# A change to a kernel

A Trainium2 kernel in raw Bass. Each change is traced through the code before it is run; then its result is given, and at the end why.

## The inputs

From the reference program:

~~~python
D_MODEL = 1024
BATCH = 1
SEQ = 512
DEPTH = 1
DEC_BATCH = 8
DEC_SEQ = 4
PAST_LEN = 2048
PAGE_SIZE = 128
HEAD_DIM = 64
NSA_HEADS = 8
NSA_KV_HEADS = 2
NSA_REP = NSA_HEADS // NSA_KV_HEADS
CMP_STRIDE = 16
CMP_BLOCK = 2 * CMP_STRIDE
CMP_HIDDEN = 2 * HEAD_DIM
SEL_BLOCK = 64
SEL_TOPN = 16
NSA_WINDOW = 512
NSA_QBLOCK = 64
DIL_HEADS = 4
DIL_CONFIGS = ((128, 1), (512, 4), (2048, 16))
N_DIL = 3
DIL_QBLOCK = 128
ROPE_THETA = 500000.0
ROPE_DIM = HEAD_DIM // 4
N_GROUPS = 4
EXPERTS_PER_GROUP = 8
N_EXPERTS = N_GROUPS * EXPERTS_PER_GROUP
EXPERT_TOPK = 2
EXPERT_FF = 256
MOE_BLOCK = 128
RMS_EPS = 1e-6
NSA_Q_DIM = NSA_HEADS * HEAD_DIM
NSA_KV_DIM = NSA_KV_HEADS * HEAD_DIM
DIL_DIM = DIL_HEADS * HEAD_DIM
SPLIT_POINTS = (NSA_Q_DIM,
                NSA_Q_DIM + 6 * NSA_KV_DIM,
                NSA_Q_DIM + 6 * NSA_KV_DIM + 3 * NSA_HEADS,
                NSA_Q_DIM + 6 * NSA_KV_DIM + 3 * NSA_HEADS + 3 * N_DIL * DIL_DIM)
~~~

The reference program's inputs, by name, type and shape:

~~~text
x_prompt: float32 [1, 512, 1024]
x_sample: float32 [8, 4, 1024]
cache_nsa_paged: float32 [1, 160, 128, 4, 2, 64]
cache_nsa_win: float32 [1, 8, 512, 2, 2, 64]
cache_dil_w128: float32 [1, 8, 128, 2, 4, 64]
cache_dil_w512: float32 [1, 8, 512, 2, 4, 64]
cache_dil_w2048: float32 [1, 8, 2048, 2, 4, 64]
page_table: int32 [8, 16]
norm_mix: float32 [1, 1024]
w_in: float32 [1, 1024, 5656]
cmp_pe_k: float32 [1, 32, 64]
cmp_w1_k: float32 [1, 2048, 128]
cmp_w2_k: float32 [1, 128, 64]
cmp_pe_v: float32 [1, 32, 64]
cmp_w1_v: float32 [1, 2048, 128]
cmp_w2_v: float32 [1, 128, 64]
w_branch_nsa: float32 [1, 512, 1024]
w_branch_dil: float32 [1, 256, 1024]
w_out: float32 [1, 1024, 1024]
norm_ffn: float32 [1, 1024]
router_grp_w: float32 [1, 1024, 4]
router_grp_b: float32 [1, 4]
router_exp_w: float32 [1, 1024, 32]
router_exp_b: float32 [1, 32]
expert_w_up: float32 [1, 32, 1024, 512]
expert_w_down: float32 [1, 32, 256, 1024]
norm_final: float32 [1024]
~~~

## The kernel

This version passes the check below. Parts that the changes do not touch are left out, as marked.

~~~python
import concourse.bass as bass
from concourse import mybir
from contextlib import ExitStack
import numpy as np
F32, I32, BF16 = mybir.dt.float32, mybir.dt.int32, mybir.dt.bfloat16
ALU, ACT, AX = mybir.AluOpType, mybir.ActivationFunctionType, mybir.AxisListType
P = 128
D = 1024
KD = D // P
TP, BS, SS = 512, 8, 4
TS = BS * SS
T = TP + TS
NT = TP // P
ROWS = [P] * NT + [TS]
HD, NH, KVH, REP = 64, 8, 2, 4
DH = 4
# ... lines 17 to 20 left out
QD, KVD, GD, DD = NH * HD, KVH * HD, 3 * NH, DH * HD
C_KV = QD
C_GATE = QD + 6 * KVD
C_DIL = C_GATE + GD
C_MRG = C_DIL + 9 * DD
C_KC, C_VC, C_KS, C_VS, C_KW, C_VW = (C_KV + i * KVD for i in range(6))
WCH = C_MRG // 11
WINDOWS = (128, 512, 2048)
# ... lines 29 to 32 left out
NG, EPG, NE, FF = 4, 8, 32, 256
BLK = 64
PER_TURN = 4
NOBODY = 1 << 12
MAXOVER = (2 * T - 1) // BLK
MAXBLK = NE + MAXOVER
MINTURNS = NE // PER_TURN
MAXTURNS = -(-MAXBLK // PER_TURN)
MAXBLK = MAXTURNS * PER_TURN
MAXOVER = MAXBLK - NE
RING = 3
FIXED = NE // 2 - 2
SLOTS = MAXBLK * BLK
SCALE = HD ** -0.5
# ... lines 47 to 53 stand in the diff
    _c += _n
K_WIDTH = _c
R_AT, _c = {}, 0
for _name, _n in (("g_order", NG), ("e_order", EPG), ("is_token", NT + 1), ("token_id", 4 * (NT + 1)), ("ones", P), ("earlier", P),
                  ("e_before", NE * NE), ("block_no", MAXOVER), ("e_no", NE), ("e_slot", NE), ("over_slot", NE),
                  ("limits", 8), ("block_from", MAXBLK + 1), ("place", BLK)):
    R_AT[_name] = (_c, _n)
    _c += _n
R_WIDTH = _c
def col_q(g):
    return C_DIL + g * 3 * DD
CREDIT = 1
# ... lines 66 to 68 left out
    def __init__(self, eng, sem, base=None):
        self.eng, self.sem, self.base, self.n = eng, sem, base, 0
# ... lines 71 to 88 left out
def bc(ap, axis, shape):
    return ap.unsqueeze(axis).to_broadcast(shape)
class Program:
# ... lines 92 to 94 left out
        self.used = []
    def sb(self, ctx, name, shape, dt=F32):
        return ctx.enter_context(self.nc.sbuf_tensor(name, shape, dt))
    def place_at(self, name, shape, dt=F32, skip=0):
        return self.nc.alloc_sbuf_tensor_at(name, shape, dt, offset=-(-self.nc.sbuf_base // 32) * 32 + skip)
    def parts_place(self, name, shape, skip=0):
        return self.place_at(name, shape, F32R, skip)
    def ps(self, ctx, name, shape):
        return ctx.enter_context(self.nc.psum_tensor(name, shape, F32))
    def sem(self, name):
        self.used.append(self.nc.alloc_semaphore(name=name))
        return self.used[-1]
    def clear_semaphores(self):
        self.nc.clear_and_free_semaphores(self.used)
        self.used = []
# ... lines 110 to 209 left out
    def project(self, hT, hT_rest, hS, w, wu, wr, s_w, rows, tables_loaded):
# ... lines 211 to 214 left out
        with ExitStack() as s:
# ... lines 216 to 223 left out
            with nc.Block() as block:
# ... lines 225 to 263 left out
                def copies(eng, which, copy, done, u, k):
                    for t in range(NT + 1):
                        n = 5 * u + t
                        if n % 2 == which:
                            eng.wait_ge(s_mm[u], (NT + 1) * k + t + 1 + CREDIT)
                            if t < NT:
                                copy(rows[:, t, bass.ds((2 * k + u) * WCH, WCH)], acc[:, n % 8, 0:WCH]).then_inc(done, 1)
# ... lines 271 to 304 left out
    def finish_rows(self, rows, qrot, src, kcT, vc, hT, hT_rest, sg):
# ... lines 306 to 308 left out
        with ExitStack() as s:
# ... lines 310 to 316 left out
            s_gt = self.lsem("gates_ready")
# ... lines 318 to 329 left out
            with nc.Block() as block:
                @block.sync
                def _(sp):
# ... lines 333 to 336 left out
                    for t in range(NT):
                        for kg in range(4):
                            c = C_KC + kg * HD
                            sp.dma_start(src[8 * t:8 * t + 8, kg], rows[:, t, c:c + HD]).then_inc(s_src, 16)
                    next_merge_w((3, 4))
                    sp.wait_ge(s_gt, NT + 1 + CREDIT)
                    def put(dst, src):
                        self.n_rows_out += 1
                        sp.dma_start(dst, src).then_inc(self.s_rows_out, 16)
# ... lines 346 to 393 left out
                def _(act):
# ... lines 395 to 403 left out
                    for t in range(NT + 1):
                        act.copy(qrot[:ROWS[t], t, :], rows[:ROWS[t], t, 0:QD]).then_inc(s_qc, 1)
                    for t in range(NT + 1):
                        g = rows[:ROWS[t], t, C_GATE:C_DIL]
                        act.activation(g, g, ACT.Sigmoid).then_inc(s_gt, 1)
# ... lines 409 to 476 left out
    def move_cache(self, sp, src, dst, b):
        src, dst = self.i[src][0], self.o[dst][0]
        w, row = src.shape[1], int(np.prod(src.shape[2:]))
# ... lines 480 to 485 left out
    def first_loads(self, rows, gain, w):
# ... lines 487 to 495 left out
        with nc.Block() as block:
# ... lines 497 to 501 left out
            def _(act):
                act.dma_start(gain, self.i["norm_mix"][0].partition_broadcast(P)).then_inc(s_gain, 16)
                act.dma_start(self.ident[:, :], self.c["ident"]).then_inc(s_id, 16)
# ... lines 505 to 508 left out
        def load_tables(sp):
# ... lines 510 to 517 left out
            for g in range(2):
                sp.dma_start(self.w2k[:, g, g * HD:(g + 1) * HD], self.i["cmp_w2_k"][0]).then_inc(s_c, 16)
# ... lines 520 to 554 left out
        def cast_masks(pool):
            pool.wait_ge(s_id, 16)
            pool.wait_ge(s_m, 16)
            pool.tensor_copy(self.ident_b[:, :], self.ident[:, :]).then_inc(s_cast, 1)
# ... lines 559 to 564 left out
    def k(self, name, parts=P):
        a, n = K_AT[name]
        return self.ks[:parts, a:a + n]
# ... lines 568 to 582 left out
    def compress_pe(self, pe, b, src, call, src_ready, beside=None):
# ... lines 584 to 651 left out
    def prompt_nsa(self, rows, qrot, kcT, vc, spare, oT):
# ... lines 653 to 662 left out
        with ExitStack() as s:
# ... lines 664 to 683 left out
            s_z = self.sem("pn_zeroed")
# ... lines 685 to 691 left out
            s_cp = self.sem("pn_cmp_probs_ready")
# ... lines 693 to 701 left out
            s_pv = self.sem("pn_pv_done")
            s_o = self.sem("pn_o_written")
            s_dc = self.sem("pn_dve_chain")
            with nc.Block() as block:
                @block.tensor
                def _(pe):
# ... lines 708 to 749 left out
                    def compressed_turned():
                        pe.wait_ge(s_cp, 1)
# ... lines 752 to 774 left out
                    def values(k):
# ... lines 776 to 796 left out
                        ins.then_inc(s_pv, 1)
# ... lines 798 to 815 left out
                def _(sp):
                    sp.dma_start(self.ks[:, :], self.c["sample"]).then_inc(s_ks, 16)
                    sp.wait_ge(s_z, 1)
# ... lines 819 to 826 left out
                def _(pool):
                    pool.memset(vcz[:, :, :], 0.0).then_inc(s_z, 1)
                    pool.memset(cx[:, :, :], 0.0).then_inc(s_z, 1)
                    for k in range(N):
# ... lines 831 to 833 left out
                        pool.tensor_tensor(part, part, bc(st[:, k % 8, 3, :], 2, [P, 2, n]), ALU.mult).then_inc(s_sc, 1)
                @block.scalar
                def _(act):
# ... lines 837 to 846 left out
                    def copy_pT(k):
                        n = step(k)[3]
                        act.wait_ge(s_t[1], k + 1)
                        if k >= 2:
                            act.wait_ge(s_pv, k - 1)
                        act.copy(pT[:, k % 2, 1, 0:n], PT[:, 1, 0:n]).then_inc(s_pc[1], 1)
                    def copy_q(c):
                        act.wait_ge(s_qt, c + 1)
                        act.copy(qT[:, c, 1, :], q_place[c][:, 1, :]).then_inc(s_qc[1], 1)
# ... lines 856 to 866 left out
                    for k in range(-4, N):
# ... lines 868 to 875 left out
                        if k == 1:
                            act.wait_ge(s_ct, 1)
                            act.copy(pcT[:, 1], PT[:, 1, :].rearrange("p (c r) -> p c r", c=PAIRS)).then_inc(s_cc[1], 1)
                @block.vector
                def _(dve):
# ... lines 881 to 887 left out
                    def weights(k):
                        c, i, j, n = step(k)
                        at = C_GATE + 6 * c + 1 + j
# ... lines 891 to 893 left out
                        dve.tensor_tensor(weight, weight, rows[:, i, at:at + 4:3], ALU.mult).then_inc(s_co, 1)
                    def copy_pT(k):
                        n = step(k)[3]
                        dve.wait_ge(s_t[0], k + 1)
                        if k >= 2:
                            dve.wait_ge(s_pv, k - 1)
# ... lines 900 to 905 left out
                    def copy_o(u):
                        c, i, j, n = step(2 * u)
                        dve.wait_ge(s_pv, 2 * u + 2)
# ... lines 909 to 915 left out
                    def compressed_probs():
# ... lines 917 to 921 left out
                        for hh in range(2):
                            at = C_GATE + 3 * hh
# ... lines 924 to 926 left out
                        dve.tensor_tensor(part, part, bc(cst[:, 1], 3, [P, 2, PAIRS * NT, NC]), ALU.mult).then_inc(s_cp, 1)
# ... lines 928 to 940 left out
                    dve.wait_ge(s_z, 2)
# ... lines 942 to 958 left out
    def prompt_dilated(self, rows, spare, oT):
# ... lines 960 to 970 left out
        with ExitStack() as s:
# ... lines 972 to 993 left out
            s_pv = self.sem("pd_pv_done")
# ... lines 995 to 997 left out
            with nc.Block() as block:
# ... lines 999 to 1008 left out
                def _(pool):
                    for k in range(N):
# ... lines 1011 to 1013 left out
                        pool.tensor_tensor(part, part, bc(st[:, k // 3 % 4, 4, g, :], 2, [P, 2, n]), ALU.mult).then_inc(s_sc, 1)
                @block.tensor
                def _(pe):
                    def turn(c, g, qk, out):
                        at = col_q(g) + qk * DD + c * P
# ... lines 1019 to 1052 left out
                    def values(k):
# ... lines 1054 to 1065 left out
                        ins.then_inc(s_pv, 1)
# ... lines 1067 to 1079 left out
                def _(act):
# ... lines 1081 to 1094 left out
                    def copy_pT(k):
                        n = step(k)[4]
                        act.wait_ge(s_t[1], k + 1)
                        if k >= 2:
                            act.wait_ge(s_pv, k - 1)
                        act.copy(pT[:, k % 2, 1, 0:n], PT[:, 1, 0:n]).then_inc(s_pc[1], 1)
                    for g in range(3):
                        act.wait_ge(s_qk, 2 * g + 2)
                        act.copy(kT[:, 0, g, :], first[g][1]).then_inc(s_qc[1], 1)
                    for k in range(-6, N):
# ... lines 1105 to 1110 left out
                        if 1 <= k < 4:
                            act.wait_ge(s_qk, 6 + 2 * k)
                            act.copy(kT[:, 1, k - 1, :], PT[:, 1, :]).then_inc(s_qc[1], 1)
                @block.vector
                def _(dve):
                    link = Link(dve, s_dc)
                    def maxima(k):
                        c, i, g, kb, n = step(k)
                        at = k // 3 % 4
                        dve.wait_ge(s_s, k + 1)
                        link(dve.tensor_reduce(st[:, at, 0, g, :], S[k % 2][:, :, 0:n], AX.X, ALU.max))
                        dve.tensor_scalar(st[:, at, 1, g, :], st[:, at, 0, g, :], -SCALE, None, ALU.mult).then_inc(s_nm, 1)
                    def max_differences(u):
                        link(dve.tensor_reduce(zs[:, 0, :], st[:, u % 4, 0].rearrange("p g h -> p h g"), AX.X, ALU.max))
                        dve.tensor_tensor(st[:, u % 4, 3], st[:, u % 4, 0], bc(zs[:, 0, :], 1, [P, 3, 2]), ALU.subtract).then_inc(s_df, 1)
                    def weights(u):
# ... lines 1127 to 1132 left out
                        dve.tensor_tensor(weight, factor, bc(zs[:, 1, :], 1, [P, 3, 2]), ALU.mult).then_inc(s_co, 1)
                    def copy_pT(k):
                        n = step(k)[4]
                        dve.wait_ge(s_t[0], k + 1)
                        if k >= 2:
                            dve.wait_ge(s_pv, k - 1)
                        dve.tensor_copy(pT[:, k % 2, 0, 0:n], PT[:, 0, 0:n]).then_inc(s_pc[0], 1)
                    def copy_o(u):
                        c, i = divmod(u, NT)
                        dve.wait_ge(s_pv, 3 * u + 3)
                        dve.tensor_copy(oT[:, QD // P + c, i * P:(i + 1) * P], O[u % 2]).then_inc(s_o, 1)
# ... lines 1144 to 1159 left out
                        if k > 0 and k % 3 == 0:
                            copy_o(k // 3 - 1)
                        if 1 <= k < 4:
                            dve.wait_ge(s_qk, 6 + 2 * k - 1)
                            dve.tensor_copy(qT[:, 1, k - 1, :], PT[:, 0, :]).then_inc(s_qc[0], 1)
                    copy_o(N // 3 - 1)
    def dilated_buffers(self):
        at = (self.nc.sbuf_top - 4 * 4 * SS * 2 * DD) // 32 * 32
        self.sd_kv1 = self.nc.alloc_sbuf_tensor_at("sd_kv1", [P, 4, SS, 2 * DD], F32, offset=at)
        self.sn_raw_at = at - 4 * STRIDE // 2 * 4 * KVD
# ... lines 1170 to 1269 stand in the diff
                        c = col_q(g) + 2 * DD
                        pool.tensor_copy(self.vnew[:, 2 * KVD + g * DD:2 * KVD + (g + 1) * DD],
                                         rows[:TS, t, c:c + DD]).then_inc(s_vn, 1)
# ... lines 1273 to 1285 stand in the diff
            qTz = self.sb(s, "sd_qTz", [P, 4, SS, P])
            e = self.sb(s, "sd_scores", [P, 480])
            ew = self.sb(s, "sd_scores_win", [P, 544])
            pT0 = self.sb(s, "sd_pT0", [P, P])
            pTz = self.sb(s, "sd_pTz", [P, 2, SS, P])
            pTn = self.sb(s, "sd_pTn", [TS, 4, P])
            pTw = self.sb(s, "sd_pTw", [P, 512])
            st = self.sb(s, "sd_stats", [P, 8])
            od = self.sb(s, "sd_o", [P, DD])
            Sd = self.ps(s, "sd_Sd", [P, 512])
# ... lines 1296 to 1299 left out
            Sn = Op[:, DD + KVD:DD + KVD + TS]
# ... lines 1301 to 1310 left out
            s_pv = {kind: self.lsem(f"sd_pv_{kind}_done") for kind in ("g1", "g2", "w", "g0")}
# ... lines 1312 to 1314 left out
            s_dc = self.lsem("sd_dve_chain")
            GROUPS = [("g1", 0, 4), ("g1", 1, 4), ("g2", 0, 4), ("g2", 1, 4), ("w", 0, 4), ("g0", 0, 2)]
            def k_block(b, m, a):
                kind, ch, _ = GROUPS[m]
                if kind == "w":
                    return kvw[:, b, a, 0:KVD]
                if kind == "g0":
                    return kv0[:, b, a * P:(a + 1) * P]
                return (kv1 if kind == "g1" else kv2)[:, b, a, ch * P:(ch + 1) * P]
            self.credit()
# ... lines 1325 to 1346 stand in the diff
                    pool.nop(nofuse=True)
                    self.gather_half(pool, 0)
                    pool.wait_ge(s_pv["g1"], 2 + CREDIT)
                    pool.nop(nofuse=True)
                    for g in range(1, RAW):
                        self.gather_half(pool, g)
                @block.tensor
                def _(pe):
                    quarter = [slice(32 * b, 32 * b + 32) for b in range(4)]
                    with pe.Fori(0, 2) as i:
                        def trans(m):
                            kind, ch, n = GROUPS[m]
                            if ch == 0:
                                pe.wait_ge(self.s_sd[kind], 64 * i + 64)
                            for b in range(4):
                                if m > 0:
                                    pe.wait_ge(s_ev[b % 2], 12 * i + 2 * m + b // 2 - 1 + CREDIT)
                                for a in range(n):
                                    ins = pe.transpose(tp[b][:, a * P:(a + 1) * P], k_block(b, m, a), self.ident[:, :])
                                ins.then_inc(s_tp, 1)
                        def score(m):
                            kind, ch, _ = GROUPS[m]
# ... lines 1369 to 1410 left out
                        pe.transpose(tq[0:TS, 3 * P:4 * P], ew[:, 512:544], self.ident[:, :]).then_inc(s_tp2, 1)
                        pe.wait_ge(s_pt, 5 * i + 5 + CREDIT)
                        for g, kv in enumerate((kv1, kv2)):
# ... lines 1414 to 1417 left out
                            ins.then_inc(s_pv[f"g{g + 1}"], 1)
                        for b, r0 in enumerate(quarter):
                            ins = pe.matmul(Op[r0, 0:DD], pT0[:, r0], kv0[:, b, DD:2 * DD], start=False, stop=False)
                        ins.then_inc(s_pv["g0"], 1)
# ... lines 1422 to 1431 left out
                        ins.then_inc(s_pv["w"], 1)
# ... lines 1433 to 1437 left out
                def copies(eng, copy, which, i):
                    for m in range(6):
# ... lines 1440 to 1444 left out
                        for b in (which, which + 2):
                            eng.wait_ge(s_tp, 24 * i + 4 * m + b + 1 + CREDIT)
                            copy(kT[:, m % 2, b, 0:w], tp[b][:, 0:w]).then_inc(s_ev[which], 1)
                @block.scalar
                def _(act):
                    with act.Fori(0, 2) as i:
# ... lines 1451 to 1456 left out
                        act.copy(pTw[:, :], tp[1][:, :]).then_inc(s_pt, 1)
                        act.wait_ge(s_tp2, 3 * i + 3 + CREDIT)
                        act.copy(pTn[:, :, :], tq[0:TS, :].rearrange("p (a r) -> p a r", a=4)).then_inc(s_pt, 1)
                @block.vector
                def _(dve):
                    with dve.Fori(0, 2) as i:
# ... lines 1463 to 1482 left out
                        dve.tensor_reduce(st[:, 1:2], ew[:, :], AX.X, ALU.max).then_inc(s_sm, 1)
# ... lines 1484 to 1491 left out
                        dve.wait_ge(s_pv["w"], i + 1 + CREDIT)
# ... lines 1493 to 1495 left out
                        dve.tensor_tensor(od[:, :].rearrange("p (h d) -> p h d", h=DH), od[:, :].rearrange("p (h d) -> p h d", h=DH),
                                          bc(k("hm_d"), 2, [P, DH, HD]), ALU.mult).then_inc(s_om, 1)
# ... lines 1498 to 1506 left out
    def sample_nsa(self, oT):
# ... lines 1508 to 1515 left out
        def add(kind, n, h, j=-1):
# ... lines 1517 to 1534 left out
        for kind, n, h, j in units[:last_tail]:
# ... lines 1536 to 1563 left out
        with ExitStack() as s:
# ... lines 1565 to 1596 left out
            s_sa, s_sd = self.sem("sn_scores_by_act"), self.sem("sn_scores_by_dve")
            s_v = self.sem("sn_v_copied")
# ... lines 1599 to 1605 left out
            with self.nc.Block() as block:
                @block.gpsimd
                def _(pool):
                    for g in range(RAW, 2 * BS):
# ... lines 1610 to 1614 left out
                        pool.wait_ge(s_v, g - RAW + 1)
# ... lines 1616 to 1618 left out
                def _(pe):
# ... lines 1620 to 1622 left out
                    def transposes(u):
# ... lines 1624 to 1633 left out
                        else:
                            pe.wait_ge(s_ex, n + 1)
                            r = pair_rows(n)
                            ident = self.ident[r, r]
                        for bank in range(2):
# ... lines 1639 to 1650 left out
                            else:
                                src = arr[:, x_units_to(u) % 2, bank].rearrange("c p d -> c (p d)")
# ... lines 1653 to 1670 left out
                    def scores(u):
                        _, n, h, _ = units[u]
                        pe.wait_ge(s_sd, 2 * n + h)
# ... lines 1674 to 1700 left out
                    def values(p):
                        misc_read_to("values", p)
                        pe.wait_ge(s_v, 4 * p + 4)
# ... lines 1704 to 1769 left out
                def _(act):
                    def copies(u):
                        kind, n, h, _ = units[u]
                        a = tp[2 * (u % 2):2 * (u % 2) + 2]
                        if kind in "kv":
                            x_free(act, u)
                            for bank in range(2):
                                act.wait_ge(s_tp, 2 * u + 1 + bank)
# ... lines 1778 to 1781 left out
                        if kind == "s":
                            if n > 0:
                                act.wait_ge(s_mm, products_to(place["s", n - 1, h]))
                            act.copy(kT[:, 8 * h + 4:8 * h + 8, :], a[1][:, :].rearrange("p (j c) -> p j c", j=4)).then_inc(s_ea, 2)
# ... lines 1786 to 1788 left out
                        if kind == "p":
                            act.copy(pT[:, 8:16, :], a[1][:, :].rearrange("p (j c) -> p j c", j=8)).then_inc(s_ea, 2)
                        else:
                            act.copy(pTn[:, :], a[1][0:TS, 0:64]).then_inc(s_ea, 2)
# ... lines 1793 to 1797 left out
                    def scores_out(u):
# ... lines 1799 to 1802 left out
                        act.copy(S[half_row(n), (8 * h + 4) * P:(8 * h + 8) * P], ss[half_row(n + 1), :]).then_inc(s_sa, 1)
                    def value_copy(n, h):
# ... lines 1805 to 1808 left out
                        act.copy(vs[:, n % 4, HP * h:HP * h + HP, :], raw[:, g % RAW, :, 3 * KVD:4 * KVD]).then_inc(s_v, 1)
# ... lines 1810 to 1817 left out
                    for kv in range(2):
                        act.copy(w1u[:, kv], self.w1[:, kv]).then_inc(s_wu, 1)
# ... lines 1820 to 1840 left out
                def _(dve):
# ... lines 1842 to 1857 left out
                    def copies(u):
                        kind, n, h, _ = units[u]
                        a = tp[2 * (u % 2):2 * (u % 2) + 2]
                        if kind in "kv":
                            x = xT[:, x_units_to(u) % XR]
                            for bank in range(2):
                                dve.wait_ge(s_ea, 2 * u + 1 + bank)
# ... lines 1865 to 1880 left out
                    def scores_out(u):
# ... lines 1882 to 1885 left out
                        dve.tensor_copy(S[half_row(n), 8 * h * P:(8 * h + 4) * P], ss[half_row(n), :]).then_inc(s_sd, 1)
# ... lines 1887 to 2014 left out
    def mix_places(self):
        at = -(-self.nc.sbuf_base // 32) * 32
        places = []
        for name, shape in (("mx_w", [P, 6, D]), ("mx_gates", [P, 2, KD, T]), ("mx_products", [P, 2, T])):
# ... lines 2019 to 2029 left out
    def mix(self, oT, x2, gain, places, wu, wd, h2T, h2, sq, lg):
# ... lines 2031 to 2037 left out
        with ExitStack() as s:
# ... lines 2039 to 2046 left out
            s_p = [self.sem(f"mx_{name}_summed") for name in ("nsa", "dil")]
            s_r = [self.sem(f"mx_{name}_gated") for name in ("nsa", "dil")]
            s_v = self.sem("mx_mixed")
# ... lines 2050 to 2067 left out
            def turned(t, half):
                return ps[:, 4 + 2 * (t % 2) + half, :].rearrange("p (a r) -> p a r", a=4)
            with nc.Block() as block:
# ... lines 2071 to 2175 left out
                def _(act):
                    def rms(t):
                        n = ROWS[t]
                        act.wait_ge(s_xr, min(2 * t + 2, LAST + 1))
                        if t == 0:
                            act.wait_ge(s_v, KD)
# ... lines 2182 to 2187 left out
                    def copy_hT(t):
                        n = ROWS[t]
                        act.wait_ge(s_tp, 2 * t + 2)
                        act.copy(h2T[:, 4:8, t * P:t * P + n], turned(t, 1)[:, :, :n]).then_inc(s_ev[1], 1)
# ... lines 2192 to 2199 left out
                def _(dve):
                    link = Link(dve, s_dve)
                    for m in range(KD):
                        if m % HK == 0:
                            dve.wait_ge(s_g[m // HK], 32)
                        if m > 0:
                            dve.wait_ge(s_v, m)
# ... lines 2207 to 2213 left out
                        dve.tensor_tensor(mixT[:, m, :], pr[:, 0, :], pr[:, 1, :], ALU.add).then_inc(s_v, 1)
# ... lines 2215 to 2233 left out
                    def copy_hT(t):
                        n = ROWS[t]
                        dve.wait_ge(s_tp, 2 * t + 1)
                        dve.tensor_copy(h2T[:, 0:4, t * P:t * P + n], turned(t, 0)[:, :, :n]).then_inc(s_ev[0], 1)
                    dve.wait_ge(s_x, 16 * (NT + 1))
                    dve.wait_ge(s_gain, 16)
                    for t in range(NT):
# ... lines 2241 to 2244 left out
                        if t == 0:
                            dve.wait_ge(s_v, KD)
# ... lines 2247 to 2254 left out
    def route_tiles(self, s, lg):
        NTT = NT + 1
        L = NG + NE
        def sb(name, shape, dt=F32):
            return self.sb(s, "rt_" + name, shape, dt)
# ... lines 2260 to 2268 left out
        both = sb("both", [P, NTT, NE], BF16)
        cnt = sb("count", [P, NE])
        nb = sb("blocks", [P, NE])
        before = sb("before", [P, NE * NE])
# ... lines 2273 to 2289 left out
        tn = sb("turns_n", [1, 1])
        return lg, gx, sc, gc, gh, ge, e8, ec, eh, oh, both, cnt, nb, sq, lm, ge2, bo, bn, po, wid, st, fs, en, posn, over, df, be, bf, tf, tn
    def route(self, tiles, wt, blk, turns):
# ... lines 2293 to 2296 left out
        with ExitStack() as s:
            wr, bias = self.wr, self.router_bias
            lg, gx, sc, gc, gh, ge, e8, ec, eh, oh, both, cnt, nb, sq, lm, ge2, bo, bn, po, wid, st, fs, en, posn, over, df, be, bf, tf, tn = tiles
# ... lines 2300 to 2310 left out
            with nc.Block() as block:
# ... lines 2312 to 2334 left out
                def _(dve):
                    link = Link(dve, s_d)
                    tt, ts, red = dve.tensor_tensor, dve.tensor_scalar, dve.tensor_reduce
# ... lines 2338 to 2346 left out
                    tt(gx[:, :, :], g, bc(sc[:, 0, :], 2, [P, NTT, NG]), ALU.subtract).then_inc(s_sub, 1)
# ... lines 2348 to 2353 left out
                    tt(sc[:, 5, :], sc[:, 2, :], sc[:, 1, :], ALU.subtract).then_inc(s_sub, 1)
# ... lines 2355 to 2359 left out
                    tt(both[:, :, :], posn[:, :, :], bc(r("is_token"), 2, [P, NTT, NE]), ALU.mult).then_inc(s_oh, 1)
# ... lines 2361 to 2404 left out
    def experts(self, wu, wd, aT, blk, turns):
# ... lines 2406 to 2408 left out
        with ExitStack() as s:
# ... lines 2410 to 2441 left out
            with nc.Block() as block:
# ... lines 2443 to 2582 left out
                def _(act):
# ... lines 2584 to 2587 left out
                    def copy_h(pair):
                        p, q, k, slot, use = pair
                        act.wait_ge(s_th[q], k + 1 + CREDIT)
                        act.copy(hT[:, q, 4:8, :], half_h[1]).then_inc(s_ha, 1)
                    def copy_act(pair):
                        p, q, k, slot, use = pair
                        act.wait_ge(s_ta, p + 1 + CREDIT)
                        act.copy(aT[:, q, :, :], tq[:, 0:2 * P].rearrange("p (a r) -> p a r", a=2)).then_inc(s_at, 1)
                    def copy_y(pair):
# ... lines 2597 to 2599 left out
                        act.copy(ys[:, q, 0:512], dn_ps[:, 0, :]).then_inc(s_ya, 1)
# ... lines 2601 to 2621 left out
                def _(dve):
                    def gate(pair):
# ... lines 2624 to 2709 left out
def shape_constants():
# ... lines 2711 to 2720 left out
    def put(name, parts):
        a, n = MASK_AT[name]
        masks[:, a:a + n] = np.concatenate(parts, 1)
    put("causal", [causal])
    put("dil0", [np.where(k >= q, 0, NEG), causal])
    for g, dil in ((1, 4), (2, 16)):
        same = np.where((q - k) % dil == 0, 0, NEG)
        put(f"dil{g}", [same] * (NT - 1) + [np.minimum(same, causal)])
    end = np.arange(32)[None, :] * STRIDE + CBLK - 1
    put("cmp", [np.where(end <= t * P + q, 0, NEG) for t in range(NT)])
    return {"route": route_constants(), "sample": sample_constants(), "cos_sin": cs, "masks": masks, "ident": np.eye(P, dtype=np.float32)}
def sample_constants():
    out = np.zeros((P, K_WIDTH), np.float32)
    def put(name, a):
        c, n = K_AT[name]
        out[:a.shape[0], c:c + n] = a.reshape(a.shape[0], n)
    r = np.arange(P)
    seq, low = r // 32, r % 32
    g, step, rep = low // 16, low // 4 % 4, low % 4
    step_d, head_d, used = low // 4, low % 4, low < 16
    step_d = np.where(used, step_d, 0)
    put("hm", (g * REP + rep)[:, None] == np.arange(NH)[None])
    put("hm_d", (head_d[:, None] == np.arange(DH)[None]) & used[:, None])
    tok = seq * SS + step
    tok_d = seq * SS + step_d
    put("row_tok", tok[:, None] == np.arange(16)[None])
    put("row_tok_d", (tok_d[:, None] == np.arange(16)[None]) & used[:, None])
# ... lines 2748 to 2754 stand in the diff
    new = np.arange(TS)[None, None, :]
    own = new // SS == tl * 4 + seq[:, None, None]
    put("new_mask", np.where(own & (new % SS <= step[:, None, None]), 0, NEG))
    dm = np.zeros((P, 2, 480))
    dm[:, :, 0:P] = np.where(np.arange(P)[None, None] >= step_d[:, None, None], 0, NEG)
    dm[:, :, 3 * P:3 * P + TS] = np.where(own & (new % SS <= step_d[:, None, None]), 0, NEG)
    for j in (1, 2):
        dm[:, :, 3 * P + j * TS:3 * P + (j + 1) * TS] = np.where(own & (new % SS == step_d[:, None, None]), 0, NEG)
    put("dil_mask", dm)
    put("win_mask", np.where(np.arange(4)[None] > step[:, None], 0, NEG))
    put("chunk_in_page", 2 * (r % 8)[:, None] + np.arange(2)[None])
    return out
def route_constants():
    out = np.zeros((P, R_WIDTH), np.float32)
    def put(name, a):
        c, n = R_AT[name]
        out[:, c:c + n] = a
    r = np.arange(P)[:, None]
    put("g_order", NG - np.arange(NG)[None])
    put("e_order", EPG - np.arange(EPG)[None])
# ... lines 2775 to 2789 left out
def decoder_layer(nc, ins, consts, outs):
    with ExitStack() as ctx:
# ... lines 2792 to 2799 left out
        p.ident = p.sb(ctx, "ident", [P, P])
# ... lines 2801 to 2809 left out
        sample_place = p.sb(sample, "sample_place", [P, max(2 * KD * WCH, K_WIDTH + 4 * P + 8 * TS + 4 * KVD + 3 * DD)])
        at = 0
        def place_for(width, parts=P):
            nonlocal at
            at += width
            return sample_place[0:parts, at - width:at]
        p.ks = place_for(K_WIDTH)
        p.qT_nsa = place_for(4 * P).rearrange("p (t j r) -> p t j r", t=2, j=2)
        p.newkT = place_for(8 * TS).rearrange("p (c t) -> p c t", c=8)
        p.vnew = place_for(2 * KVD + 3 * DD, TS)
        p.o_win = place_for(2 * KVD).rearrange("p (t c) -> p t c", t=2)
        p.gate_rows = p.sb(sample, "gate_rows", [P, 2, 3])
        p.page_rows = p.sb(sample, "page_rows", [P, 3, BS], I32)
        p.w1_rest = p.parts_place("cmp_w1_rest", [P, 2, 16, P])
        p.w1 = p.sb(sample, "cmp_w1", [P, 2, 16, P])
        p.w2k = p.sb(sample, "cmp_w2_k", [P, 2, P])
        p.w2v = p.sb(sample, "cmp_w2_v", [P, HD])
        p.peT = p.sb(sample, "cmp_peT", [P, 2, 16])
# ... lines 2828 to 2833 stand in the diff
        p.cs = p.sb(rows_life, "cos_sin", [P, NT + 1, 2, HALF])
        rows_as_parts = p.parts_place("rows_as_parts", [P, NT + 1, C_MRG])
        rows = p.sb(rows_life, "rows", [P, NT + 1, C_MRG])
        p.x_src = [ins["x_prompt"][0, t * P:(t + 1) * P, :] for t in range(NT)]
        p.x_src.append(ins["x_sample"].rearrange("b s d -> (b s) d"))
        QR = (NT + 1) * QD
        w_upper = p.parts_place("w_in_upper", [P, 2, KD, WCH])
        p.merge_w_upper = p.parts_place("merge_w_upper", [P, MERGE_RING, KD, P], skip=4 * QR)
        place = p.sb(rows_life, "qrot_and_spare", [P, QR + NT * (QD + DD)])
        qrot = place[:, 0:QR].rearrange("p (t c) -> p t c", c=QD)
        spare = place[:, QR:QR + NT * (QD + DD)]
        kcT = p.sb(rows_life, "prompt_kcT", [P, NCH_P - 1])
        vc = p.sb(rows_life, "prompt_vc", [NCH_P - 1, KVD])
        with ExitStack() as source:
            rest_place = p.parts_place("w_in_rest", [P, 2 * KD - NT - 1, WCH])
            hS = p.place_at("hT_sample", [P, KD, TS], skip=4 * (2 * KD - NT - 1) * WCH)
            pc_src = p.sb(source, "prompt_cmp_source", [NCH_P, 4, STRIDE, HD])
# ... lines 2851 to 2888 left out
        with ExitStack() as s:
# ... lines 2890 to 2894 left out
            at = (nc.sbuf_top - up - down) // 32 * 32
# ... lines 2896 to 2919 left out
    arrays, ins, consts, outs = {}, {}, {}, {}
# ... lines 2921 to 2923 left out
        ins[name] = nc.dram_tensor(f"in_{name}", a.shape, mybir.dt.from_np(a.dtype), kind="ExternalInput").ap()
# ... lines 2925 to 2928 left out
    for name, shape in OUTS:
# ... lines 2930 to 2933 left out
~~~

## The check

Each version is built for the chip and then run in the instruction-level simulator with its race detector on. The run must end, and the outputs must be finite and agree with the reference within bounds. A version can fail by a data race, a semaphore race, a deadlock, NaN or inf, wrong values, a read of memory that it has not written, or a refusal by the build. The simulator fills memory that was never written with NaN and refuses most reads of bytes that still belong to an earlier tile. The race detector takes semaphore waits and drains, with what follows from them, as order. Queue order serves between TensorE's matmuls and transposes, except in the row-tile case below; on another engine it does not order a compute instruction's write after an earlier compute instruction's read, whatever the distance. It also counts as data races, when nothing orders them, two engines on one PSUM bank and 32-partition quadrant, reads included; two matmuls from different row tiles of one tiling mode into one bank and quadrant; and two Pool instructions in which different Q7 cores both read or both write the same 16 partitions, the cores being counted from each operand's start partition. A wait on an engine's compute instruction covers its earlier compute instructions. Most reads of SBUF or PSUM bytes last written under another tensor's name are refused, padding included.

## Change 1, to the kernel above

~~~diff
--- before.py
+++ after.py
@@ -47,7 +47,7 @@
 MASK_AT = {"causal": (0, P), "dil0": (P, 2 * P), "dil1": (3 * P, NT * P), "dil2": (7 * P, NT * P), "cmp": (11 * P, NT * 32)}
 MASKS_WIDTH = 12 * P
 K_AT, _c = {}, 0
-for _name, _n in (("hm", NH), ("hm_d", DH), ("row_tok", 16), ("row_tok_d", 16), ("esel", 2 * P), ("esel_d", 2 * P),
+for _name, _n in (("hm", NH), ("hm_d", DH), ("row_tok", 16), ("row_tok_d", 16), ("esel", 2 * P),
                   ("row_group", P), ("jmask", SS * P), ("new_mask", 2 * TS), ("dil_mask", 2 * 480), ("win_mask", 4),
                   ("chunk_in_page", 2)):
     K_AT[_name] = (_c, _n)
@@ -1170,100 +1170,100 @@
         self.sn_raw = self.nc.alloc_sbuf_tensor_at("sn_raw", [P, RAW, STRIDE // 2, 4 * KVD], F32, offset=self.sn_raw_at)
         self.s_raw = [self.sem(f"sn_raw_loaded{j}") for j in range(RAW)]
         self.s_sd = {kind: self.sem(f"sd_{kind}_loaded") for kind in ("g1", "g2", "w", "g0")}
+        at = self.dilated_at
+        for name, shape in (("kv0", [P, 4, 2 * DD]), ("kv2", [P, 4, SS, 2 * DD]), ("kvw", [P, 4, 4, 2 * KVD])):
+            self.sd_kv[name] = self.nc.alloc_sbuf_tensor_at(f"sd_{name}", shape, F32, offset=at)
+            at += 4 * int(np.prod(shape[1:]))
     def load_group1(self, sp, i):
         cache = self.i["cache_dil_w512"][0].rearrange("b t k h d -> b t (k h d)")
         for b in range(4):
             sp.dma_start(self.sd_kv1[:, b], cache[4 * i + b:4 * i + b + 1].rearrange("o (c j) x -> c (o j) x", j=4)
                          ).then_inc(self.s_sd["g1"], 16)
+    def load_group2(self, sp, i):
+        cache = self.i["cache_dil_w2048"][0].rearrange("b t k h d -> b t (k h d)")
+        for b in range(4):
+            sp.dma_start(self.sd_kv["kv2"][:, b], cache[4 * i + b:4 * i + b + 1].rearrange("o (c j) x -> c (o j) x", j=16)[:, 0:SS, :]
+                         ).then_inc(self.s_sd["g2"], 16)
+    def load_windows(self, sp, i):
+        win = self.i["cache_nsa_win"][0].rearrange("b t k g d -> b t (k g d)")
+        cache = self.i["cache_dil_w128"][0].rearrange("b t k h d -> b t (k h d)")
+        for b in range(4):
+            sp.dma_start(self.sd_kv["kvw"][:, b], win[4 * i + b:4 * i + b + 1].rearrange("o (c j) x -> c (o j) x", j=4)
+                         ).then_inc(self.s_sd["w"], 16)
+        for b in range(4):
+            sp.dma_start(self.sd_kv["kv0"][:, b], cache[4 * i + b:4 * i + b + 1].rearrange("o c x -> c (o x)")
+                         ).then_inc(self.s_sd["g0"], 16)
     def sample_queries(self, rows, qrot):
         nc = self.nc
         k = self.k
         t = NT
         with ExitStack() as s:
-            row = self.sb(s, "sq_rows", [P, 4, QD])
-            red = self.sb(s, "sq_reduced", [P, 4, KVD])
-            sel = [self.ps(s, f"sq_selected{j}", [P, 512]) for j in range(4)]
-            tr = [self.ps(s, f"sq_turned{j}", [P, 512]) for j in range(2)]
+            row = self.sb(s, "sq_gates", [P, 2, GD])
+            tr = self.ps(s, "sq_turned", [P, 14, TS])
             nk = self.ps(s, "sq_new_k", [P, 8, TS])
-            s_nk, s_vn = self.sem("sq_new_k_turned"), self.sem("sq_new_copied")
-            s_sel, s_row = self.sem("sq_rows_selected"), self.sem("sq_rows_ready")
-            s_tr, s_cp = self.sem("sq_rows_turned"), self.sem("sq_queries_copied")
-            s_v = self.sem("sq_dve_chain")
-            srcs = [("nsa", rows[:TS, t, 0:QD]), ("nsa", qrot[:TS, t, :])]
-            srcs += [("dil", rows[:TS, t, col_q(g):col_q(g) + DD]) for g in range(3)]
-            srcs += [("gate", rows[:TS, t, C_GATE:C_DIL])]
-            jobs = [(tl, j, kind, src) for tl in range(2) for j, (kind, src) in enumerate(srcs)]
-            turned = [n for n, job in enumerate(jobs) if job[2] != "gate"]
-            def turns_before(n):
-                return sum(m < n for m in turned)
+            gt = self.ps(s, "sq_gates_by_row", [P, 2, GD])
+            s_z = self.sem("sq_queries_zeroed")
+            s_tr, s_nk, s_gt = self.sem("sq_queries_turned"), self.sem("sq_new_k_turned"), self.sem("sq_gates_selected")
+            s_cp = [self.sem("sq_queries_by_act"), self.sem("sq_queries_by_dve")]
+            s_vn, s_v = self.sem("sq_new_copied"), self.sem("sq_dve_chain")
             with nc.Block() as block:
                 @block.sync
                 def _(sp):
                     self.load_group1(sp, 0)
+                    self.load_group2(sp, 0)
+                    self.load_windows(sp, 0)
                 @block.tensor
                 def _(pe):
+                    for j, src in enumerate((rows[:TS, t, 0:QD], qrot[:TS, t, :])):
+                        for c in range(4):
+                            pe.transpose(tr[:, 4 * j + c, :], src[:, c * P:(c + 1) * P], self.ident[:TS, :TS])
+                    for g in range(3):
+                        for ch in range(2):
+                            c = col_q(g) + ch * P
+                            ins = pe.transpose(tr[:, 8 + 2 * g + ch, :], rows[:TS, t, c:c + P], self.ident[:TS, :TS])
+                    ins.then_inc(s_tr, 1)
                     cols = [C_KS, C_KW] + [col_q(g) + DD + ch * P for g in range(3) for ch in range(2)]
                     for j, c in enumerate(cols):
                         ins = pe.transpose(nk[:, j, :], rows[:TS, t, c:c + P], self.ident[:TS, :TS])
                     ins.then_inc(s_nk, 1)
-                    for n in range(len(jobs) + 2):
-                        if n < len(jobs):
-                            tl, j, kind, src = jobs[n]
-                            e = k("esel_d" if kind == "dil" else "esel", TS)[:, tl * P:(tl + 1) * P]
-                            if n >= 4:
-                                pe.wait_ge(s_row, n - 3)
-                            pe.matmul(sel[n % 4][:, 0:src.shape[1]], e, src, start=True, stop=True).then_inc(s_sel, 1)
-                        if n - 2 in turned:
-                            m, kind = n - 2, jobs[n - 2][2]
-                            before = turns_before(m)
-                            pe.wait_ge(s_row, m + 1)
-                            if before >= 2:
-                                pe.wait_ge(s_cp, before - 1)
-                            for ch in range(1 if kind == "nsa" else 2):
-                                ins = pe.transpose(tr[before % 2][:, ch * P:(ch + 1) * P],
-                                                   (red[:, m % 4, :] if kind == "nsa" else row[:, m % 4, ch * P:(ch + 1) * P]),
-                                                   self.ident[:, :])
-                            ins.then_inc(s_tr, 1)
+                    for tl in range(2):
+                        ins = pe.matmul(gt[:, tl, :], k("esel", TS)[:, tl * P:(tl + 1) * P], rows[:TS, t, C_GATE:C_DIL],
+                                        start=True, stop=True)
+                    ins.then_inc(s_gt, 1)
                 @block.scalar
                 def _(act):
-                    for m in turned:
-                        tl, j, kind, _ = jobs[m]
-                        before = turns_before(m)
-                        act.wait_ge(s_tr, before + 1)
-                        if kind == "nsa":
-                            act.copy(self.qT_nsa[:, tl, j, :], tr[before % 2][:, 0:P]).then_inc(s_cp, 1)
-                        else:
-                            act.copy(self.qT_dil[:, tl, 2 * (j - 2):2 * (j - 2) + 2, :],
-                                     tr[before % 2][:, 0:2 * P].rearrange("p (a r) -> p a r", a=2)).then_inc(s_cp, 1)
+                    act.wait_ge(s_z, 1)
+                    act.wait_ge(s_tr, 1)
+                    for j in range(2):
+                        for h in range(NH):
+                            g, rep = divmod(h, REP)
+                            dst = self.qT_nsa[g * HD:(g + 1) * HD, :, j, :].rearrange("p t (s x) -> p t s x", s=4)
+                            act.copy(dst[:, :, :, g * 16 + rep:g * 16 + 16:4],
+                                     tr[h % 2 * HD:h % 2 * HD + HD, 4 * j + h // 2, :].rearrange("p (t s x) -> p t s x", t=2, s=4)
+                                     ).then_inc(s_cp[0], 1)
                 @block.vector
                 def _(dve):
                     link = Link(dve, s_v)
-                    for n, (tl, j, kind, _) in enumerate(jobs):
-                        dve.wait_ge(s_sel, n + 1)
-                        if n >= 4 and turns_before(n - 3):
-                            dve.wait_ge(s_tr, turns_before(n - 3))
-                        r, c, ps = row[:, n % 4], red[:, n % 4, :], sel[n % 4]
-                        if kind == "nsa":
-                            link(dve.tensor_tensor(r.rearrange("p (h d) -> p h d", h=NH),
-                                                   ps[:, :].rearrange("p (h d) -> p h d", h=NH),
-                                                   bc(k("hm"), 2, [P, NH, HD]), ALU.mult))
-                            dve.tensor_reduce(c.rearrange("p (g d) -> p g d", g=KVH),
-                                              r.rearrange("p (g r d) -> p g d r", g=KVH, r=REP),
-                                              AX.X, ALU.add).then_inc(s_row, 1)
-                        elif kind == "dil":
-                            dve.tensor_tensor(r[:, 0:DD].rearrange("p (h d) -> p h d", h=DH),
-                                              ps[:, 0:DD].rearrange("p (h d) -> p h d", h=DH),
-                                              bc(k("hm_d"), 2, [P, DH, HD]), ALU.mult).then_inc(s_row, 1)
-                        else:
-                            link(dve.tensor_tensor(r[:, 0:GD].rearrange("p (h x) -> p h x", h=NH),
-                                                   ps[:, 0:GD].rearrange("p (h x) -> p h x", h=NH),
-                                                   bc(k("hm"), 2, [P, NH, 3]), ALU.mult))
-                            dve.tensor_reduce(self.gate_rows[:, tl, :],
-                                              r[:, 0:GD].rearrange("p (h x) -> p x h", h=NH), AX.X, ALU.add).then_inc(s_row, 1)
+                    dve.wait_ge(s_z, 2)
+                    dve.wait_ge(s_tr, 1)
+                    for g in range(3):
+                        for h in range(DH):
+                            dst = self.qT_dil[h % 2 * HD:h % 2 * HD + HD, :, 2 * g + h // 2, :].rearrange("p t (s x) -> p t s x", s=4)
+                            dve.tensor_copy(dst[:, :, :, h:16:4],
+                                            tr[h % 2 * HD:h % 2 * HD + HD, 8 + 2 * g + h // 2, :].rearrange("p (t s x) -> p t s x", t=2, s=4)
+                                            ).then_inc(s_cp[1], 1)
                     dve.wait_ge(s_nk, 1)
                     dve.tensor_copy(self.newkT[:, :, :], nk[:, :, :]).then_inc(s_vn, 1)
+                    dve.wait_ge(s_gt, 1)
+                    link(dve.tensor_tensor(row[:, :, :].rearrange("p t (h x) -> p t h x", h=NH),
+                                           gt[:, :, :].rearrange("p t (h x) -> p t h x", h=NH),
+                                           bc(bc(k("hm"), 2, [P, NH, 3]), 1, [P, 2, NH, 3]), ALU.mult))
+                    dve.tensor_reduce(self.gate_rows[:, :, :], row[:, :, :].rearrange("p t (h x) -> p t x h", h=NH),
+                                      AX.X, ALU.add).then_inc(s_vn, 1)
                 @block.gpsimd
                 def _(pool):
+                    pool.memset(self.qT_nsa[:, :, :, :], 0.0).then_inc(s_z, 1)
+                    pool.memset(self.qT_dil[:, :, :, :], 0.0).then_inc(s_z, 1)
                     pool.tensor_copy(self.vnew[:, 0:KVD], rows[:TS, t, C_VS:C_VS + KVD]).then_inc(s_vn, 1)
                     pool.tensor_copy(self.vnew[:, KVD:2 * KVD], rows[:TS, t, C_VW:C_VW + KVD]).then_inc(s_vn, 1)
                     for g in range(3):
@@ -1273,13 +1273,10 @@
     def sample_dilated(self, oT):
         nc = self.nc
         k = self.k
-        win = self.i["cache_nsa_win"][0].rearrange("b t k g d -> b t (k g d)")
-        caches = [self.i[f"cache_dil_w{w}"][0].rearrange("b t k h d -> b t (k h d)") for w in WINDOWS]
         with ExitStack() as s:
-            kv0 = self.sb(s, "sd_kv0", [P, 4, 2 * DD])
-            kv2 = self.sb(s, "sd_kv2", [P, 4, SS, 2 * DD])
-            kvw = self.sb(s, "sd_kvw", [P, 4, 4, 2 * KVD])
-            kv1 = self.sd_kv1
+            assert self.nc.sbuf_base == self.dilated_at
+            self.sb(s, "sd_kv_place", [P, 4 * 2 * DD * (1 + SS) + 4 * 4 * 2 * KVD])
+            kv0, kv1, kv2, kvw = self.sd_kv["kv0"], self.sd_kv1, self.sd_kv["kv2"], self.sd_kv["kvw"]
             kT = self.sb(s, "sd_kT", [P, 2, 4, 512])
             qT = self.sb(s, "sd_qT", [P, 6, P])
             qTw = self.sb(s, "sd_qTw", [P, P])
@@ -1325,22 +1322,12 @@
             with nc.Block() as block:
                 @block.sync
                 def _(sp):
-                    for i in range(2):
-                        if i > 0:
-                            sp.wait_ge(s_pv["g1"], i + CREDIT)
-                            self.load_group1(sp, i)
-                            sp.wait_ge(s_pv["g2"], i + CREDIT)
-                        for b in range(4):
-                            sp.dma_start(kv2[:, b], caches[2][4 * i + b:4 * i + b + 1].rearrange("o (c j) x -> c (o j) x", j=16)[:, 0:SS, :]
-                                         ).then_inc(self.s_sd["g2"], 16)
-                        if i > 0:
-                            sp.wait_ge(s_pv["w"], i + CREDIT)
-                        for b in range(4):
-                            sp.dma_start(kvw[:, b], win[4 * i + b:4 * i + b + 1].rearrange("o (c j) x -> c (o j) x", j=4)
-                                         ).then_inc(self.s_sd["w"], 16)
-                        for b in range(4):
-                            sp.dma_start(kv0[:, b], caches[0][4 * i + b:4 * i + b + 1].rearrange("o c x -> c (o x)")
-                                         ).then_inc(self.s_sd["g0"], 16)
+                    sp.wait_ge(s_pv["g1"], 1 + CREDIT)
+                    self.load_group1(sp, 1)
+                    sp.wait_ge(s_pv["g2"], 1 + CREDIT)
+                    self.load_group2(sp, 1)
+                    sp.wait_ge(s_pv["w"], 1 + CREDIT)
+                    self.load_windows(sp, 1)
                 @block.gpsimd
                 def _(pool):
                     pool.wait_ge(s_pv["g1"], 1 + CREDIT)
@@ -2748,7 +2735,6 @@
     tt = np.arange(TS)[:, None, None]
     tl = np.arange(2)[None, :, None]
     put("esel", tt == tl * 16 + tok[None, None, :])
-    put("esel_d", (tt == tl * 16 + tok_d[None, None, :]) & used[None, None, :])
     grp = seq * 8 + g * 4 + step
     put("row_group", grp[:, None] == grp[None])
     put("jmask", np.broadcast_to((np.arange(SS)[:, None] == step_d[None]) & used[None], (P, SS, P)))
@@ -2828,6 +2814,7 @@
         p.pe_bias = p.sb(sample, "cmp_pe_bias", [P, 2])
         dilated = sample.enter_context(ExitStack())
         p.qT_dil = p.sb(dilated, "qT_dil", [P, 2, 6, P])
+        p.dilated_at, p.sd_kv = nc.sbuf_base, {}
         rows_life = dilated.enter_context(ExitStack())
         p.ident_b = p.sb(rows_life, "ident_bf16", [P, P], BF16)
         p.masks_b = p.sb(rows_life, "masks_bf16", [P, MASKS_WIDTH], BF16)
~~~

### Trace

1. Hunks in order.
- `K_AT`: drops `esel_d`, so `K_WIDTH` shrinks by 256 columns.
- `dilated_buffers`: new `sd_kv0`, `sd_kv2`, `sd_kvw` placed from `self.dilated_at`; new `load_group2` and `load_windows` increment `s_sd` of g2, w, g0.
- `sample_queries`: the selection, mask and turn pipeline is replaced by direct transposes into `tr` [P,14,TS], with scattered copies by ACT and DVE, zeroing by Pool, and `gt` for gates. Semaphores `s_z`, `s_tr`, `s_nk`, `s_gt`, `s_cp[0..1]`, `s_vn`, `s_v`.
- `sample_dilated`: the three buffers become one reservation `sd_kv_place`, with an assert on the base; the sync block only reloads for trip 1.
- `sample_constants`: `put("esel_d")` goes.
- `decoder_layer`: `dilated_at` is taken after `qT_dil`.

2. Constants. The new `K_WIDTH` is 8+4+16+16+256+128+512+64+960+4+2 = 1970. `sample_place` takes the larger of 2·8·328 = 5248 and 1970+512+256+512+768 = 4018, so its size is unchanged. The only printed reader of `esel_d` was the removed `e = k("esel_d" ...)`, and the writer is removed with it. `tok_d` and `used` still feed `row_tok_d` and `jmask`.

3. Do the early loads overwrite live rows? Per partition, kv0 is 4·512·4 = 8192 B, kv2 32768 B and kvw 16384 B: 57344 B from `dilated_at`. The same region holds `ident_b` at 256 B, `masks_b` at 3072 B, `cos_sin` at 5·2·8·4 = 320 B, then `rows` at offset 3648. One row tile is 3608·4 = 14432 B, so tile 4 begins at 3648+57728 = 61376, beyond 57344. `sample_queries` reads `rows[:TS, t]` with t = NT = 4, and `qrot` lies after `rows`. Its own reads are therefore clear of the loads. Tiles 0 to 3 are overwritten. The call order and the wait on `s_rows_out`, whose DMAs read `rows`, stand in lines left out, so nothing rests on them.

4. Names and reservation. `sd_kv_place` has 4·512·5 + 4096 = 14336 floats = 57344 B, exactly the three buffers. The loads write and `k_block` reads through the same handles, so no bytes are read under another name. `qT_dil` is 6144 B, a multiple of 32, so with aligned starts the base after it stays aligned for the assert. The printed `rows_life` allocations move it, and what frees them before `sample_dilated` stands in lines left out.

5. Load counts. Trip i = 0 has `pe.wait_ge(self.s_sd[kind], 64 * i + 64)`: four DMAs of 16 give 64 for each kind. Trip 1 needs 128; `load_group1(sp, 1)`, `load_group2(sp, 1)` and `load_windows(sp, 1)` supply the second 64 after `s_pv` of g1, g2, w reaches 1+CREDIT. kv0 is reloaded after the w wait only. The old block also put the kv0 loads after that same wait, and in the PE program the g0 increment is issued before the w one. The problem statement lets a wait on an engine's compute instruction cover its earlier compute instructions, so kv0's readers, which are matmuls, are covered.

6. Query indexing. A row is seq·32 + g·16 + step·4 + rep and a token is tl·16 + seq·4 + step. For h = 5, g = 1 and rep = 1: the source is partitions 64 to 127 of slot 4j+2, the head pair 4 and 5; the destination is partitions 64 to 127, inner positions 17, 21, 25, 29. With s and t split off, these are g·16+rep+4·step. For h = 3, g = 0 and rep = 3: source partitions 64 to 127 go to 0 to 63, at positions 3, 7, 11, 15. For the dilated part, h = 3 goes from slot 8+2g+1, upper half, to positions 3, 7, 11, 15, that is step·4+head. All these values agree with the old mask and reduce. Shapes are [64,2,4,4] on both sides.

7. Zeroing. Pool increments `s_z` after `qT_nsa` and again after `qT_dil`. ACT waits for 1 before writing the first, DVE for 2 before the second. Both destinations are ordered. GpSimd touches SBUF only.

8. Gates. `gt[:, tl, :]` is [P,24], written by complete matmuls in disjoint columns. DVE waits `s_gt`, multiplies by `hm` broadcast to [P,2,8,3], and `link` covers the read of `row` by `tensor_reduce`. Heads are summed to [P,2,3], matching `gate_rows`.

9. PSUM access, engine by engine. `tr` is 14·32·4 = 1792 B per partition in one PSUM tensor, under one 2 KiB bank. PE fills slots 0 to 13 and then `ins.then_inc(s_tr, 1)`. Who reads next? ACT: `act.wait_ge(s_z, 1)`, `act.wait_ge(s_tr, 1)`, then 16 copies from `tr[h % 2 * HD:..., 4 * j + h // 2, :]`, slots 0 to 7. DVE: `dve.wait_ge(s_z, 2)`, `dve.wait_ge(s_tr, 1)`, then 12 `tensor_copy` from slots 8 to 13 of the same `tr`.
Does anything order the two? ACT's copies increment `s_cp[0]` and DVE's increment `s_cp[1]`, and neither is waited on in this block. The `s_z` thresholds only delay the starts. At the first trip, ACT with j = 0, h = 0 reads partitions 0 to 63 at bytes 0 to 127; DVE with g = 0, h = 0 reads partitions 0 to 63 at bytes 1024 to 1151. The bank and quadrants are the same; only the columns differ. In the middle, h = 1 puts both on partitions 64 to 127. The last copies, ACT h = 7 and DVE h = 3, again share the upper half.

10. Is disjoint-column reading allowed? The Trainium skill's page on PSUM, the Partial Sum Buffer, says that two engines on one bank and 32-partition quadrant collide even when both only read and the columns are disjoint, and that guards must go by bank and quadrant. The check names the same case as a data race. The removed code had only ACT reading the `tr` banks and only DVE reading the `sel` banks, so this sharing is new.

11. Could the placement of `tr` save it? A bank boundary exactly between slots 7 and 8 would be needed. `tr` is the first `ps` tensor of this function; starting on a bank it occupies bytes 0 to 1791 of it, with both engines' slots inside. Separately, whether raw PSUM allocation pads `nk` and `gt` to their own banks is not shown; packing would only add collisions.

12. Weighing. The query indexing, zeroing, buffer sizes and load counts hold. The unseen wait for outgoing row DMAs is only a possible fault, and also a race. The ACT and DVE reads of `tr` are unordered on every schedule, and the values themselves would be right. The forecast is a data race reported in `sample_queries`, as a PSUM bank conflict between ScalarE and VectorE.

Verdict before the run: it fails with a data race (chance of passing: 5 in 100).

### Result

The version failed with a data race.

~~~text
PsumBankConflict: PSUM bank conflict (core 0): DVE READ(sq_turned) and the earlier Activation READ(sq_turned) both use PSUM bank 0, partitions 0-31, and nothing orders them: the earlier instruction is Activation instruction #341 and engine DVE is only synchronized with Activation instructions through #326.
Prior Instruction I-5264 : ACT TensorCopy out=[dt.float32@sample_place_set+337988:[[5248, 64], [256, 2], [32, 4], [4, 4]]] in=[dt.float32@sq_turned_set+224:[[448, 64], [1, 32]]]  update:S[sq_queries_by_act]++1
Current Instruction I-5270 : DVE TensorCopy wait:S[sq_queries_turned]>=1 out=[dt.float32@qT_dil_set:[[1536, 64], [768, 2], [32, 4], [4, 4]]] in=[dt.float32@sq_turned_set+256:[[448, 64], [1, 32]]]  update:S[sq_queries_by_dve]++1
~~~

## Trying a fix

Step 9 found it. ACT's I-5264 is its copy for `j = 1`, `h = 6` (offset 224, slot 7); DVE's I-5270 is its first copy (offset 256, slot 8). DVE can wait for ACT's last `s_cp[0]`; splitting `tr` would depend on unseen bank placement.

~~~diff
--- before.py
+++ after.py
@@ -1247,4 +1247,5 @@
                     dve.wait_ge(s_z, 2)
                     dve.wait_ge(s_tr, 1)
+                    dve.wait_ge(s_cp[0], 2 * NH)
                     for g in range(3):
                         for h in range(DH):
~~~

ACT makes 2·8 = 16 increments of `s_cp[0]`, so the wait for `2 * NH` orders all its reads of `sq_turned` before DVE's first. ACT waits only for Pool and PE, so no cycle forms. Two risks remain: `nk` and `gt` sharing a bank while PE writes `gt`, and the early loads racing with row DMAs, whose waits are left out. Neither looks likely. Chance of passing: 84 in 100.

The patched version passed the check.

The run confirms that sixteen counted ACT copies before the first DVE copy close the conflict; the patched version was not run on a chip. The patch cures the fault but adds more order than needed: separate banks for slots 0 to 7 and 8 to 13 would need no wait between the two engines. Even in the one bank, it also orders the sixteenth ACT copy, which reads partitions 64 to 127, before the first DVE copy, which reads partitions 0 to 63. The bank risk in the forecast did not show.

## Why change 1 failed

The check's rule decides: two engines on one bank and 32-partition quadrant conflict unless ordered, reads included. The Trainium skill's PSUM page says the same. Before the change one engine read each bank group: ACT the `tr` tensors, DVE the `sel` tensors.

A chip would meet the fault too when the reads overlap. The page measured a ScalarE read with a VectorE read raising `PSUM_COLLISION`, even at disjoint columns, with wrong data mostly returned. The failing version was not run on a chip.

The trace in hindsight. The forecast before the run was right; steps 9 and 10 decided it.

Step 12's "the values themselves would be right" holds for the index arithmetic alone, which the patched version keeps. It is false for a chip when the reads overlap: the PSUM page says that colliding readers mostly get wrong data.

Step 3 is false in "Tiles 0 to 3 are overwritten": tile 3 starts at 46944 and the loads end at 57344, so only its first 10400 of 14432 B are hit.

Step 3 left the wait on `s_rows_out` to left-out lines. The patched version keeps those early loads, so the check accepts them. Step 11 doubted the banks of `nk` and `gt`. PE writes both with no wait on ACT's reads of `tr`, and writes `gt` with no wait on DVE's read of `nk`. The pass therefore points to three separate banks.

To carry over. When a change leaves two of TensorE, ScalarE and VectorE accessing PSUM, in one tensor or in several, check that their accesses lie in different banks or 32-partition quadrants, or that something, such as a semaphore wait, orders them; that the columns are disjoint, or that both only read, is not enough.
